# A change to a kernel

A Trainium2 kernel in Tile. Each change is traced through the code before it is run; then its result is given, and at the end why.

## The inputs

From the reference program:

~~~python
D_MODEL = 1024
BATCH = 1
SEQ = 512
DEPTH = 1
MOBA_HEADS = 8
MOBA_HEAD_DIM = 64
MOBA_BLOCK = 256
MOBA_TOPK = 3
MOBA_QCHUNK = 64
SWA_Q_HEADS = 8
SWA_KV_HEADS = 2
SWA_HEAD_DIM = 64
SWA_WINDOW = 128
SWA_BLOCK = 128
MEM_HEADS = 4
MEM_HEAD_DIM = 128
MEM_LEN = 256
NUM_BUCKETS = 32
MAX_EXACT = NUM_BUCKETS // 2
REL_MAX_DISTANCE = 128
N_SELF_HEADS = MOBA_HEADS + SWA_Q_HEADS
FFN_HIDDEN = 2816
CONV_WIDTH = 3
RMS_EPS = 1e-6
MOBA_W = MOBA_HEADS * MOBA_HEAD_DIM
SWA_QW = SWA_Q_HEADS * SWA_HEAD_DIM
SWA_KVW = SWA_KV_HEADS * SWA_HEAD_DIM
MEM_W = MEM_HEADS * MEM_HEAD_DIM
IN_SPLITS = (MOBA_W, MOBA_W, MOBA_W, SWA_QW, SWA_KVW, SWA_KVW, MEM_W, D_MODEL, D_MODEL, D_MODEL)
IN_WIDTH = 3 * MOBA_W + SWA_QW + 2 * SWA_KVW + MEM_W + 3 * D_MODEL
kernel_name = "hybrid_moba_swa_mem_convffn"
_drawn_inputs = setup_inputs
def setup_inputs(seed: int = 0) -> dict:
    key = jax.random.key(seed)
    ks = jax.random.split(key, 20)
    L, D, F = DEPTH, D_MODEL, FFN_HIDDEN
    return {
        "x": _normal(ks[0], (BATCH, SEQ, D), 1.0),
        "mem": _normal(ks[1], (BATCH, MEM_LEN, D), 1.0),
        "norm_mix_pre": 1.0 + _normal(ks[2], (L, D), 0.05),
        "norm_mix_post": 1.0 + _normal(ks[3], (L, D), 0.05),
        "norm_ffn_pre": 1.0 + _normal(ks[4], (L, D), 0.05),
        "norm_ffn_post": 1.0 + _normal(ks[5], (L, D), 0.05),
        "norm_mem": 1.0 + _normal(ks[6], (L, D), 0.05),
        "w_in": _normal(ks[7], (L, D, IN_WIDTH), D ** -0.5),
        "rel_bias": _normal(ks[8], (NUM_BUCKETS, N_SELF_HEADS), 0.3),
        "swa_sinks": _normal(ks[9], (L, SWA_Q_HEADS), 1.0),
        "w_mem_kv": _normal(ks[10], (L, D, 2 * MEM_W), D ** -0.5),
        "w_branch_moba": _normal(ks[11], (L, MOBA_W, D), MOBA_W ** -0.5),
        "w_branch_swa": _normal(ks[12], (L, SWA_QW, D), SWA_QW ** -0.5),
        "w_branch_mem": _normal(ks[13], (L, MEM_W, D), MEM_W ** -0.5),
        "w_out": _normal(ks[14], (L, D, D), D ** -0.5),
        "w_ffn_up": _normal(ks[15], (L, D, 2 * F), D ** -0.5),
        "ffn_conv_w": _normal(ks[16], (L, CONV_WIDTH, 2 * F), CONV_WIDTH ** -0.5),
        "ffn_conv_b": _normal(ks[17], (L, 2 * F), 0.02),
        "w_ffn_down": _normal(ks[18], (L, F, D), F ** -0.5),
    }
def setup_inputs(seed=0):
    import zlib
    import numpy as np
    out = dict(_drawn_inputs(seed))
    spreads = {}
    factors = {'ffn_conv_b': 3.461}
    for name, (base, spread) in spreads.items():
        noise = np.random.default_rng([zlib.crc32(name.encode()), seed]).standard_normal(out[name].shape)
        drawn = base * np.exp(spread * noise) if base else spread * noise
        out[name] = __import__('jax').numpy.asarray(drawn.astype(out[name].dtype))
    for name, factor in factors.items():
        out[name] = (out[name] * factor).astype(out[name].dtype)
    return out
~~~

## The kernel

This version passes the check below.

~~~python
import math
from contextlib import ExitStack
import numpy as np
import concourse.bass as bass
import concourse.tile as tile
from concourse import mybir
from concourse.masks import make_identity
from concourse._compat import with_exitstack
F32 = mybir.dt.float32
F32R = mybir.dt.float32r
AF = mybir.ActivationFunctionType
ALU = mybir.AluOpType
AX = mybir.AxisListType
PSUM = bass.MemoryType.PSUM
DRAM = bass.MemoryType.DRAM
P = 128
SEQ = 512
D = 1024
KD = D // P
TT = SEQ // P
MEM_LEN = 256
FH = 2816
NF = FH // P
EPS = 1e-6
BIG = 1e30
VLEN = 640
LATE = 4
C_QMB, C_KMB, C_VMB, C_QSW, C_KSW, C_QME = 0, 512, 1024, 1536, 2048, 2304
C_GMB, C_GSW, C_GME = 2816, 3840, 4864
@with_exitstack
def tile_hybrid_layer(
    ctx: ExitStack,
    tc: tile.TileContext,
    x, mem, norm_mix_pre, norm_mix_post, norm_ffn_pre, norm_ffn_post, norm_mem,
    w_in, rel_bias, swa_sinks, w_mem_kv, w_branch_moba, w_branch_swa, w_branch_mem,
    w_out, w_ffn_up, ffn_conv_w, ffn_conv_b, w_ffn_down,
    onehot, maskrow, out,
):
    nc = tc.nc
    act, dve, pool, pe, sp = nc.scalar, nc.vector, nc.gpsimd, nc.tensor, nc.sync
    x2, mem2, out2 = x[0], mem[0], out[0]
    win, wkv = w_in[0], w_mem_kv[0]
    cp = ctx.enter_context(tc.tile_pool(name="cp", bufs=1))
    wp = ctx.enter_context(tc.tile_pool(name="wp", bufs=3))
    mp = ctx.enter_context(tc.tile_pool(name="mp", bufs=2))
    pp = ctx.enter_context(tc.tile_pool(name="pp", bufs=2, space=PSUM))
    dr = ctx.enter_context(tc.tile_pool(name="dr", bufs=1, space=DRAM))
    ctx.enter_context(tc.manual_schedule(engines={mybir.EngineType.PE}))
    ap_stack = ExitStack()
    ap = ap_stack.enter_context(tc.tile_pool(name="ap", bufs=2))
    count = [0]
    def T(pool_, shape, dt, tag, bufs=None):
        count[0] += 1
        kw = {} if bufs is None else {"bufs": bufs}
        return pool_.tile(shape, dt, tag=tag, name=f"{tag}_{count[0]}", **kw)
    def PT(tag):
        return T(pp, [P, 512], F32, tag, {"pj": 2, "s": 3, "t": 2, "o": 1}[tag])
    def ring():
        return T(ap, [P, 512], F32R, "r", 23)
    def oring():
        return T(ap, [P, 512], F32R, "oT", 16)
    def tiny(n):
        return T(cp, [P, n], F32, f"tiny{n}", 12)
    def split(hi, lo, src, scale=None, eng=dve):
        if scale is None:
            act.activation(hi, src, AF.Copy)
            eng.tensor_tensor(lo, src, hi.bitcast(F32), op=ALU.subtract)
        else:
            act.activation(hi, src, AF.Copy, scale=scale)
            dve.scalar_tensor_tensor(lo, src, scale, hi.bitcast(F32), op0=ALU.mult, op1=ALU.subtract)
    stream = []
    units = {}
    issued = [0]
    on_pool = {0}
    def issue(upto):
        while issued[0] <= min(upto, len(stream) - 1):
            i = issued[0]
            src, into = stream[i]
            k, c = src.shape[0] // P, src.shape[1]
            raw = T(wp, [P, 1024], F32, "raw", 4)
            view = raw[:].rearrange("p (k c) -> p k c", k=k)
            sp.dma_start(view, src.rearrange("(k p) c -> p k c", p=P))
            if into is None:
                dst = T(wp, [P, 1024], F32R, "whi", 3)[:], T(wp, [P, 1024], F32R, "wlo", 3)[:]
            else:
                dst = into()
            h3, l3 = (a.rearrange("p (k c) -> p k c", k=k) for a in dst)
            split(h3, l3, view, eng=pool if i in on_pool else dve)
            units[i] = (h3, l3)
            issued[0] += 1
    def block(src, into=None):
        stream.append((src, into))
        return len(stream) - 1
    def unit(i):
        issue(i + 1)
        return units[i]
    def mm3(ps, wh, wl, xh, xl, start, stop):
        pe.matmul(ps, wh, xh, start=start, stop=False)
        pe.matmul(ps, wh, xl, start=False, stop=False)
        pe.matmul(ps, wl, xh, start=False, stop=stop)
    def product(idx, c0, act_h, act_l, kc, evac, n=SEQ, every=2):
        u = unit(idx)
        ps = PT("pj")
        for k in range(kc):
            mm3(ps[:, 0:n], u[0][:, k, c0 : c0 + P], u[1][:, k, c0 : c0 + P], act_h(k), act_l(k), k == 0, k == kc - 1)
            if (k + 1) % every == 0:
                if k == kc - 1:
                    evac(ps)
                yield
    class Filler:
        def __init__(self):
            self.tasks = []
            self.at = 0
            self.gen = None
        def add(self, name, *args, **kw):
            self.tasks.append((name, args, kw))
        def step(self, n):
            for _ in range(n):
                for p_ in pending:
                    p_[0] += 1
                while self.at < len(self.tasks):
                    if self.gen is None:
                        _, args, kw = self.tasks[self.at]
                        self.gen = product(*args, **kw)
                    try:
                        next(self.gen)
                        break
                    except StopIteration:
                        self.gen = None
                        self.at += 1
        def until(self, name):
            last = max(i for i, t in enumerate(self.tasks) if t[0] == name)
            while self.at <= last:
                self.step(1)
    fill = Filler()
    pending = []
    def later(f):
        pending.append([0, f])
    def flush(age=2):
        while pending and pending[0][0] >= age:
            pending.pop(0)[1]()
    col = lambda c: block(win[:, c : c + P])
    def merge_blocks(gcol, wb, c2):
        return [col(gcol + (2 * c2 + j) * P) for j in range(2)] + [block(wb[:, c2 * 256 : c2 * 256 + 256])]
    def moba_blocks(pr):
        return [col(c + pr * P) for c in (C_QMB, C_KMB, C_VMB)]
    b_mem = [block(wkv[:, c * P : (c + 1) * P]) for c in range(8)]
    b_qme = [col(C_QME + h * P) for h in range(4)]
    b_ksw, b_vsw = col(C_KSW), col(C_KSW + P)
    b_qsw = [col(C_QSW + pr * P) for pr in range(4)]
    b_gme = [merge_blocks(C_GME, w_branch_mem[0], c2) for c2 in range(4)]
    b_mb = [moba_blocks(0)]
    b_gsw = []
    for pr in range(1, 4):
        b_mb.append(moba_blocks(pr))
        b_gsw.append(merge_blocks(C_GSW, w_branch_swa[0], pr - 1))
    b_gsw.append(merge_blocks(C_GSW, w_branch_swa[0], 3))
    b_gmb = [merge_blocks(C_GMB, w_branch_moba[0], c2) for c2 in range(4)]
    b_out = [[block(w_out[0][k * P : (k + 1) * P, :]) for k in range(KD)] for _ in range(2)]
    b_up = []
    for f in range(NF):
        for c in (f, NF + f):
            b_up.append(block(w_ffn_up[0][:, c * P : (c + 1) * P], (lambda: extra_unit()) if len(b_up) == 2 else None))
    b_down = [block(w_ffn_down[0][k * P : (k + 1) * P, :], None if k < NF - LATE else (lambda k=k: late_unit(k))) for k in range(NF)]
    on_pool.update(b_out[1][1::2] + b_up[0:4:2])
    mem_t = []
    for t in range(2):
        mem_t.append([T(mp, [P, 512], F32, "mx", 8)[:] for _ in range(2)])
        for h in range(2):
            sp.dma_start(mem_t[t][h], mem2[t * P : (t + 1) * P, h * 512 : (h + 1) * 512])
    issue(0)
    gains = T(mp, [P, 512], F32, "gt", 2)
    for j, g in enumerate((norm_mem, norm_mix_pre, norm_ffn_pre)):
        sp.dma_start(gains[8 * j : 8 * j + 8, 0:P], g[0].rearrange("(k p) -> k p", p=P))
    ident = T(cp, [P, P], F32, "ident")
    make_identity(nc, ident)
    mhalf = T(cp, [P, 4], F32, "mhalf")
    pool.memset(mhalf[:], -0.5)
    def root(ss):
        v, r = tiny(1), tiny(1)
        dve.scalar_tensor_tensor(v[:], ss[:, 0:1], EPS, ss[:, 1:2], op0=ALU.add, op1=ALU.add)
        pool.tensor_tensor(r[:], v[:], mhalf[:, 0:1], op=ALU.pow)
        return r
    def rstd(halves):
        ss = tiny(2)
        junk = [T(mp, [P, 512], F32, "o", 3) for _ in range(2)]
        act.activation(junk[0][:], halves[0], AF.Square, scale=1.0 / math.sqrt(D), accum_out=ss[:, 0:1])
        dve.scalar_tensor_tensor(junk[1][:], halves[1], 1.0 / D, halves[1], op0=ALU.mult, op1=ALU.mult, accum_out=ss[:, 1:2])
        return root(ss)
    def norm_rows(halves):
        r = rstd(halves)
        for h in halves:
            dve.tensor_scalar(h, h, r[:], None, op0=ALU.mult)
    def transposed(rows, k, tag, hi, lo, gcol):
        ps = PT(tag)
        n = len(rows) * P
        for t, halves in enumerate(rows):
            pe.transpose(ps[:, t * P : (t + 1) * P], halves[k // 4][:, (k % 4) * P : (k % 4 + 1) * P], ident[:])
        split(hi, lo, ps[:, 0:n], gam[:, gcol + k : gcol + k + 1])
    psg = PT("t")
    pe.transpose(psg[:, 0:24], gains[0:24, 0:P], ident[0:24, 0:24])
    gam = T(cp, [P, 24], F32, "gam")
    dve.tensor_copy(gam[:], psg[:, 0:24])
    crow = ffn_conv_w.rearrange("l t (c p) -> (l t c) p", p=P)
    brow = ffn_conv_b.rearrange("l (c p) -> (l c) p", p=P)
    ra, rb_ = T(mp, [P, 512], F32, "op", 2), T(mp, [P, 512], F32, "gt", 2)
    sp.dma_start(ra[:, 0:P], crow[0:P, :])
    sp.dma_start(rb_[0:4, 0:P], crow[P:132, :])
    sp.dma_start(rb_[4:48, 0:P], brow)
    psc = PT("t")
    pe.transpose(psc[:, 0:P], ra[:, 0:P], ident[:])
    pe.transpose(psc[:, P:176], rb_[0:48, 0:P], ident[0:48, 0:48])
    conv = T(cp, [P, 176], F32, "conv")
    dve.tensor_copy(conv[:], psc[:, 0:176])
    for t in range(2):
        norm_rows(mem_t[t])
    memT = [oring() for _ in range(KD)]
    mem_h = lambda k: memT[k][:, 0:MEM_LEN]
    mem_l = lambda k: memT[k][:, MEM_LEN:SEQ]
    k_me, v_me = {}, {}
    def keep_k_me(h):
        def f(ps):
            kt = ring()
            split(kt[:, 0:MEM_LEN], kt[:, MEM_LEN:SEQ], ps[:, 0:MEM_LEN])
            k_me[h] = kt
        return f
    def keep_v_me(h):
        def f(ps):
            vs = T(mp, [P, 512], F32, "o", 3)
            act.activation(vs[:, 0:MEM_LEN], ps[:, 0:MEM_LEN], AF.Copy)
            def turn():
                pt = PT("t")
                for b in range(2):
                    pe.transpose(pt[:, b * P : (b + 1) * P], vs[:, b * P : (b + 1) * P], ident[:])
                vt = ring()
                split(vt[:, 0:MEM_LEN], vt[:, MEM_LEN:SEQ], pt[:, 0:MEM_LEN])
                v_me[h] = vt
            later(turn)
        return f
    mem_turn = lambda k: transposed(mem_t, k, "ststs"[k % 5], mem_h(k), mem_l(k), 0)
    for h in range(4):
        fill.add(f"kme{h}", b_mem[h], 0, mem_h, mem_l, KD, keep_k_me(h), n=MEM_LEN, every=2 if h else 1)
    for k in range(5):
        mem_turn(k)
    for k in range(5, KD):
        fill.step(1)
        mem_turn(k)
    fill.until("kme0")
    issue(3)
    x_t = []
    for t in range(TT):
        if t < 2:
            x_t.append([T(mp, [P, 512], F32, "mx", 8)[:] for _ in range(2)])
        else:
            xt = T(mp, [P, 1280], F32, "P", 2)
            x_t.append([xt[:, 0:512], xt[:, 512:1024]])
        for h in range(2):
            sp.dma_start(x_t[t][h], x2[t * P : (t + 1) * P, h * 512 : (h + 1) * 512])
    for h in range(4):
        fill.add(f"vme{h}", b_mem[4 + h], 0, mem_h, mem_l, KD, keep_v_me(h), n=MEM_LEN)
    for t in range(TT):
        fill.until(f"kme{t}")
        norm_rows(x_t[t])
    hTh = T(mp, [P, KD, SEQ], F32R, "hT", 2)
    hTl = T(mp, [P, KD, SEQ], F32R, "hT", 2)
    for h in range(4):
        fill.step(2)
        flush()
        transposed(x_t, 2 * h, "s", hTh[:, 2 * h, :], hTl[:, 2 * h, :], 8)
        fill.until(f"vme{h}")
        transposed(x_t, 2 * h + 1, "s", hTh[:, 2 * h + 1, :], hTl[:, 2 * h + 1, :], 8)
    h_h = lambda k: hTh[:, k, :]
    h_l = lambda k: hTl[:, k, :]
    oh = T(mp, [P, 1280], F32, "P", 2)
    sp.dma_start(oh[:, 0:VLEN], onehot)
    rb = T(mp, [P, 512], F32, "o", 3)
    pool.memset(rb[:, 0:P], 0.0)
    sp.dma_start(rb[0:32, 0:16], rel_bias)
    mrow = T(mp, [P, 1280], F32, "P", 2)
    sp.dma_start(mrow[0:16, 0:VLEN], maskrow)
    sink = T(cp, [P, 8], F32, "sink")
    nsink = T(cp, [P, 8], F32, "nsink")
    sp.dma_start(sink[:], bass.AP(tensor=swa_sinks.tensor, offset=swa_sinks.offset, ap=[[0, P], [1, 8]]))
    bvec = dr.tile([16, VLEN], F32, name="bvec")
    def bias_rows():
        for c0, c1 in ((0, 512), (512, VLEN)):
            ps = PT("t")
            pe.matmul(ps[:, 0 : c1 - c0], rb[:, 0:P], oh[:, c0:c1], start=True, stop=True)
            dve.scalar_tensor_tensor(mrow[0:16, c0:c1], ps[0:16, 0 : c1 - c0], -1.0, mrow[0:16, c0:c1], op0=ALU.mult, op1=ALU.add)
        sp.dma_start(bvec[:], mrow[0:16, 0:VLEN])
    bias_tiles = {}
    def bias_tile(head):
        n = 512 if head < 8 else 256
        tb = T(ap, [P, 512], F32, "tb", 2)
        sp.dma_start(tb[:, 0:n], bass.AP(tensor=bvec.tensor, offset=bvec.offset + head * VLEN, ap=[[1, P], [1, n]]))
        bias_tiles[head] = tb
    got = {}
    def q_pair(name):
        def f(ps):
            qa, qb = ring(), ring()
            for q, s, o in ((qa, 0, 64), (qb, 64, 0)):
                act.activation(q[s : s + 64], ps[s : s + 64], AF.Copy, scale=-0.125)
                dve.scalar_tensor_tensor(q[o : o + 64], ps[s : s + 64], -0.125, q[s : s + 64].bitcast(F32), op0=ALU.mult, op1=ALU.subtract)
            got[name] = (qa, qb)
        return f
    def k_pair(name):
        def f(ps):
            res = []
            pr_ = ps[:, ::-1]
            for s, o in ((0, 64), (64, 0)):
                kh, kl = ring(), ring()
                act.activation(kh[s : s + 64], pr_[s : s + 64], AF.Copy)
                dve.tensor_tensor(kl[s : s + 64], pr_[s : s + 64], kh[s : s + 64].bitcast(F32), op=ALU.subtract)
                act.activation(kh[o : o + 64], kh[s : s + 64].bitcast(F32), AF.Copy)
                dve.tensor_copy(kl[o : o + 64], kl[s : s + 64].bitcast(F32))
                res.append((kh, kl))
            got[name] = res
        return f
    def v_pair(name):
        def f(ps):
            vs = T(mp, [P, 512], F32, "o", 3)
            act.activation(vs[:], ps[:, ::-1], AF.Copy)
            def turn():
                pt = PT("t")
                for b in range(TT):
                    pe.transpose(pt[:, b * P : (b + 1) * P], vs[:, b * P : (b + 1) * P], ident[:])
                p3 = pt[:].rearrange("p (b c) -> p b c", b=TT)
                res = []
                for j in range(2):
                    v3 = ring()[:].rearrange("p (b c) -> p b c", b=TT)
                    split(v3[:, :, 0:64], v3[:, :, 64:128], p3[:, :, j * 64 : (j + 1) * 64])
                    res.append(v3)
                got[name] = res
            later(turn)
        return f
    def normalize(pt_, offs, sums):
        rc = tiny(4)
        dve.reciprocal(rc[:], sums[:])
        for i, (o, n) in enumerate(offs):
            dve.tensor_scalar(pt_[:, o : o + n], pt_[:, o : o + n], rc[:, i : i + 1], None, op0=ALU.mult)
    def transpose_out(blocks):
        n = len(blocks) * P
        ps = PT("t")
        for i, b in enumerate(blocks):
            pe.transpose(ps[:, i * P : (i + 1) * P], b, ident[:])
        hi = T(ap, [P, 512], F32R, "pt", 5)
        lo = T(ap, [P, 512], F32R, "pt", 5)
        split(hi[:, 0:n], lo[:, 0:n], ps[:, 0:n])
        return hi, lo
    def pv(po, v3, b, o0, pair, m0, n, first=False, last=False):
        pe.matmul(po[:, o0 : o0 + n], v3[:, 3 - b, :], pair[0][:, m0 : m0 + n], start=first, stop=False, skip_group_check=True)
        pe.matmul(po[:, o0 : o0 + n], v3[:, 3 - b, :], pair[1][:, m0 : m0 + n], start=False, stop=last, skip_group_check=True)
    def o_half(po, opair, s):
        tmp = T(mp, [P, 512], F32, "o", 3)
        act.activation(tmp[0:64], po[64:128], AF.Copy)
        dve.tensor_tensor(opair[s : s + 64], po[0:64], tmp[0:64], op=ALU.add)
    def o_split(src):
        oh_, ol_ = oring(), oring()
        split(oh_[:], ol_[:], src)
        return oh_, ol_
    def self_scores(q, kk, i, k0, n, tb, dst, limit, mn, sm):
        ps = PT("s")
        for j in range(2):
            pe.matmul(ps[:, 0:n], q[:, i * P : (i + 1) * P], kk[j][:, k0 : k0 + n], start=j == 0, stop=j == 1)
        dve.tensor_tensor_reduce(dst, ps[:, 0:n], tb[:, 0:n], 1.0, limit, ALU.add, ALU.min, mn[:, i : i + 1])
        act.activation(dst, dst, AF.Exp, bias=mn[:, i : i + 1], scale=-1.0, accum_out=sm[:, i : i + 1])
    def moba_head(head, q, kk, v3, opair, s0):
        offs = [(0, 128), (128, 256), (384, 384), (768, 512)]
        p_ = T(mp, [P, 1280], F32, "P", 2)
        mn, sm = tiny(4), tiny(4)
        blk = lambda i, b: p_[:, offs[i][0] + (i - b) * P : offs[i][0] + (i - b + 1) * P]
        def score(i):
            o, n = offs[i]
            self_scores(q, kk, i, 512 - n, n, bias_tiles[head], p_[:, o : o + n], 3e38, mn, sm)
        for i in (3, 2, 1):
            score(i)
        yield
        score(0)
        normalize(p_, offs, sm)
        yield
        t0 = transpose_out([blk(i, 0) for i in range(4)])
        t1 = transpose_out([blk(1, 1), blk(2, 1), blk(3, 1), blk(3, 3)])
        yield
        po = PT("o")
        pv(po, v3, 0, 0, t0, 0, 512, first=True)
        t2 = transpose_out([blk(2, 2), blk(3, 2)])
        pv(po, v3, 1, 128, t1, 0, 384)
        pv(po, v3, 3, 384, t1, 384, 128)
        yield
        pv(po, v3, 2, 256, t2, 0, 256, last=True)
        o_half(po, opair, s0)
        yield
    def swa_head(head, q, kk, v3, opair, s0):
        offs = [(0, 128), (128, 256), (384, 256), (640, 256)]
        p_ = T(mp, [P, 1280], F32, "P", 2)
        mn, sm, es = tiny(4), tiny(4), tiny(4)
        blk = lambda i, b: p_[:, offs[i][0] + (i - b) * P : offs[i][0] + (i - b + 1) * P]
        def score(i):
            o, n = offs[i]
            self_scores(q, kk, i, (3 - i) * P, n, bias_tiles[8 + head], p_[:, o : o + n], nsink[:, head : head + 1], mn, sm)
        for i in (3, 2, 1):
            score(i)
        yield
        score(0)
        act.activation(es[:], mn[:], AF.Exp, bias=sink[:, head : head + 1])
        dve.tensor_tensor(sm[:], sm[:], es[:], op=ALU.add)
        normalize(p_, offs, sm)
        yield
        t0 = transpose_out([blk(0, 0), blk(1, 0), blk(2, 2), blk(3, 2)])
        t1 = transpose_out([blk(1, 1), blk(2, 1), blk(3, 3)])
        yield
        po = PT("o")
        pv(po, v3, 0, 0, t0, 0, 256, first=True)
        pv(po, v3, 2, 256, t0, 256, 256)
        pv(po, v3, 1, 128, t1, 0, 256)
        pv(po, v3, 3, 384, t1, 256, 128, last=True)
        o_half(po, opair, s0)
        yield
    def mem_head(q, kt, vt, out_):
        qh, ql = q
        p_ = T(mp, [P, 1280], F32, "P", 2)
        mn, sm = tiny(4), tiny(4)
        for g in range(2):
            ps = PT("s")
            for j in range(2):
                isl = slice((2 * g + j) * P, (2 * g + j + 1) * P)
                dst = ps[:, j * 256 : (j + 1) * 256]
                pe.matmul(dst, qh[:, isl], kt[:, 0:256], start=True, stop=False)
                pe.matmul(dst, qh[:, isl], kt[:, 256:512], start=False, stop=False)
                pe.matmul(dst, ql[:, isl], kt[:, 0:256], start=False, stop=True)
            dve.tensor_reduce(mn[:, 2 * g : 2 * g + 2], ps[:].rearrange("p (a b) -> p a b", a=2), axis=AX.X, op=ALU.min)
            for j in range(2):
                i = 2 * g + j
                act.activation(p_[:, i * 256 : (i + 1) * 256], ps[:, j * 256 : (j + 1) * 256], AF.Exp, bias=mn[:, i : i + 1], scale=-1.0, accum_out=sm[:, i : i + 1])
            yield
        normalize(p_, [(i * 256, 256) for i in range(4)], sm)
        pts = [transpose_out([p_[:, i * 256 + b * P : i * 256 + (b + 1) * P] for i in range(4)]) for b in range(2)]
        yield
        po = PT("o")
        for b in range(2):
            mm3(po[:], vt[:, b * P : (b + 1) * P], vt[:, 256 + b * P : 256 + (b + 1) * P], pts[b][0][:], pts[b][1][:], b == 0, b == 1)
        out_.append(o_split(po[:]))
        yield
    def drive(gen, steps):
        for n in steps:
            next(gen)
            fill.step(n)
            flush()
        assert next(gen, None) is None
    merged, mT, gates = [], [], {}
    def add_merge(branch, c2, blocks, oT):
        def gate(j):
            def f(ps):
                g = T(mp, [P, 512], F32, "gt", 2)
                act.activation(g[:], ps[:], AF.Tanh, scale=0.5)
                gates[j] = g
            return f
        def mix(j):
            def f(ps):
                g, c = gates[j], 2 * c2 + j
                if branch == 0:
                    m = T(mp, [P, 512], F32, "mx", 8)
                    merged.append(m)
                    dve.scalar_tensor_tensor(m[:], g[:], 1.0, ps[:], op0=ALU.add, op1=ALU.mult)
                else:
                    dve.scalar_tensor_tensor(g[:], g[:], 1.0, ps[:], op0=ALU.add, op1=ALU.mult)
                    pool.tensor_tensor(merged[c][:], merged[c][:], g[:], op=ALU.add)
                if branch == 2:
                    mh, ml = ring(), ring()
                    split(mh[:], ml[:], merged[c][:], 0.5)
                    mT.append((mh, ml))
            return f
        for j in range(2):
            fill.add(f"gate{branch}_{2 * c2 + j}", blocks[j], 0, h_h, h_l, KD, gate(j))
        for j in range(2):
            fill.add(f"mix{branch}_{2 * c2 + j}", blocks[2], j * P, lambda k: oT[k][0][:], lambda k: oT[k][1][:], 4, mix(j))
    o_me, o_sw, o_mb = [], [], []
    def q_mem(h):
        def f(ps):
            qh, ql = ring(), ring()
            split(qh[:], ql[:], ps[:], -1.0 / math.sqrt(128.0))
            got[f"qme{h}"] = (qh, ql)
        return f
    add = lambda name, idx, evac: fill.add(name, idx, 0, h_h, h_l, KD, evac)
    for h in range(4):
        add(f"qme{h}", b_qme[h], q_mem(h))
    add("ksw", b_ksw, k_pair("ksw"))
    add("vsw", b_vsw, v_pair("vsw"))
    for pr in range(4):
        add(f"qsw{pr}", b_qsw[pr], q_pair(f"qsw{pr}"))
    fill.until("qme0")
    flush(0)
    bias_rows()
    for h in range(4):
        fill.until(f"qme{h}")
        drive(mem_head(got[f"qme{h}"], k_me[h], v_me[h], o_me), (2, 3, 2, 1))
    bias_tile(8)
    dve.tensor_scalar(nsink[:], sink[:], -1.0, None, op0=ALU.mult)
    for c2 in range(4):
        add_merge(0, c2, b_gme[c2], o_me)
    def add_moba(pr):
        for nm, idx, kind in zip("qkv", b_mb[pr], (q_pair, k_pair, v_pair)):
            add(f"{nm}mb{pr}", idx, kind(f"{nm}mb{pr}"))
    add_moba(0)
    for pr in range(4):
        fill.until(f"qsw{pr}")
        flush(0)
        opair = T(mp, [P, 512], F32, "op", 2)
        for j in range(2):
            h = 2 * pr + j
            bias_tile(8 + h + 1 if h < 7 else 0)
            drive(swa_head(h, got[f"qsw{pr}"][j], got["ksw"][h // 4], got["vsw"][h // 4], opair, 64 * j), (2, 3, 2, 0))
        o_sw.append(o_split(opair[:]))
    for pr in range(1, 4):
        add_moba(pr)
        add_merge(1, pr - 1, b_gsw[pr - 1], o_sw)
    add_merge(1, 3, b_gsw[3], o_sw)
    for c2 in range(4):
        add_merge(2, c2, b_gmb[c2], o_mb)
    for pr in range(4):
        fill.until(f"vmb{pr}")
        if len(pending):
            fill.step(2)
        flush(0)
        opair = T(mp, [P, 512], F32, "op", 2)
        for j in range(2):
            h = 2 * pr + j
            if h < 7:
                bias_tile(h + 1)
            drive(moba_head(h, got[f"qmb{pr}"][j], got[f"kmb{pr}"][j], got[f"vmb{pr}"][j], opair, 64 * j), (2, 3, 2, 1, 0))
        o_mb.append(o_split(opair[:]))
    fill.until("mix2_7")
    gpost = [T(ap, [P, 512], F32, "tb", 2) for _ in range(2)]
    for h in range(2):
        sp.dma_start(gpost[h][:], bass.AP(tensor=norm_mix_post.tensor, offset=norm_mix_post.offset + h * 512, ap=[[0, P], [1, 512]]))
    x1 = {}
    h1l = T(mp, [P, KD, SEQ], F32R, "hT", 2)
    h1h = T(mp, [P, KD, SEQ], F32R, "hT", 2)
    for t in range(TT):
        x1[t] = [T(mp, [P, 512], F32, "mx", 8) for _ in range(2)]
        for h in range(2):
            sp.dma_start(x1[t][h][:], x2[t * P : (t + 1) * P, h * 512 : (h + 1) * 512])
    def post_norm(banks, gain):
        ss = tiny(2)
        ys = []
        for h in range(2):
            junk = T(mp, [P, 512], F32, "o", 3)
            act.activation(junk[:], banks[h][:], AF.Square, scale=1.0 / math.sqrt(D), accum_out=ss[:, h : h + 1])
            y = T(mp, [P, 512], F32, "gt" if h else "op", 2)
            dve.tensor_tensor(y[:], banks[h][:], gain[h][:], op=ALU.mult)
            ys.append(y)
        return root(ss), ys
    def mix_norm(t, banks):
        r, ys = post_norm(banks, gpost)
        for h in range(2):
            dve.scalar_tensor_tensor(x1[t][h][:], ys[h][:], r[:], x1[t][h][:], op0=ALU.mult, op1=ALU.add)
        r2 = rstd([a[:] for a in x1[t]])
        for h in range(2):
            dve.tensor_scalar(ys[h][:], x1[t][h][:], r2[:], None, op0=ALU.mult)
        return [y[:] for y in ys]
    def h1_turn(half, rows, k, tag):
        c = slice(half * 256, half * 256 + 256)
        transposed(rows, k, tag, h1h[:, k, c], h1l[:, k, c], 16)
    def out_block(banks, half, k, t, u):
        for h in range(2):
            a = slice((2 * half + t) * P, (2 * half + t + 1) * P)
            mh, ml = mT[k]
            wh, wl = u[0][:, 0, h * 512 : (h + 1) * 512], u[1][:, 0, h * 512 : (h + 1) * 512]
            st, end = k == 0, k == KD - 1
            pe.matmul(banks[t][h][:], mh[:, a], wh, start=st, stop=False)
            pe.matmul(banks[t][h][:], mh[:, a], wl, start=False, stop=False)
            pe.matmul(banks[t][h][:], ml[:, a], wh, start=False, stop=end)
            if turns and half == 1 and k >= KD - 2:
                turns.pop(0)()
    rows, turns = {}, []
    for half, tags in ((0, ("ss", "tt")), (1, (("pj", "pj"), "so"))):
        banks = [[PT(tg) for tg in tags[t]] for t in range(2)]
        late = []
        for k in range(KD):
            u = unit(b_out[half][k])
            out_block(banks, half, k, 0, u)
            if k < KD - 2:
                out_block(banks, half, k, 1, u)
            else:
                late.append((k, u))
        rows[half] = [mix_norm(2 * half, banks[0])]
        for k, u in late:
            out_block(banks, half, k, 1, u)
        rows[half].append(mix_norm(2 * half + 1, banks[1]))
        turns = [(lambda k=k: h1_turn(0, rows[0], k, "t")) for k in range(KD)]
    extra = [T(mp, [P, 1280], F32R, "P", 2) for _ in range(2)]
    extra_unit = lambda: tuple(e[:, 0:1024] for e in extra)
    early = {}
    for i in range(3):
        ps = PT("pj" if i < 2 else "s")
        u = unit(b_up[i])
        for k in range(KD):
            mm3(ps[:, 0:256], u[0][:, k], u[1][:, k], h1h[:, k, 0:256], h1l[:, k, 0:256], k == 0, k == KD - 1)
        early[i] = (ps, u)
    turn1 = lambda k: h1_turn(1, rows[1], k, "tstso"[k % 5])
    for k in range(5):
        turn1(k)
    ap_stack.close()
    fp = ctx.enter_context(tc.tile_pool(name="fp", bufs=2))
    gT = T(fp, [P, NF, SEQ], F32, "gT", 1)
    def conv_tile(i):
        f, val = i // 2, i % 2
        ch = f + NF * val
        if i in early:
            ps, u = early[i]
            issue(b_up[i] + 1)
            a = 256
        else:
            u = unit(b_up[i])
            ps = PT("pj")
            a = 0
        for k in range(KD):
            mm3(ps[:, a:512], u[0][:, k], u[1][:, k], h1h[:, k, a:512], h1l[:, k, a:512], k == 0, k == KD - 1)
            if i == 0 and k + 5 < KD:
                turn1(k + 5)
        c = T(fp, [P, 512], F32, "c", 4)
        act.activation(c[:], ps[:], AF.Identity, scale=conv[:, 88 + ch : 89 + ch], bias=conv[:, 132 + ch : 133 + ch])
        dve.scalar_tensor_tensor(c[:, 1:512], ps[:, 0:511], conv[:, 44 + ch : 45 + ch], c[:, 1:512], op0=ALU.mult, op1=ALU.add)
        dve.scalar_tensor_tensor(c[:, 2:512], ps[:, 0:510], conv[:, ch : ch + 1], c[:, 2:512], op0=ALU.mult, op1=ALU.add)
        return c
    for f in range(NF):
        cg = conv_tile(2 * f)
        act.activation(cg[:], cg[:], AF.Gelu_apprx_tanh)
        cv = conv_tile(2 * f + 1)
        pool.tensor_tensor(gT[:, f, :], cg[:], cv[:], op=ALU.mult)
    gffn = [T(fp, [P, 512], F32, "gffn", 2) for _ in range(2)]
    for h in range(2):
        sp.dma_start(gffn[h][:], bass.AP(tensor=norm_ffn_post.tensor, offset=norm_ffn_post.offset + h * 512, ap=[[0, P], [1, 512]]))
    order = (2, 3, 0, 1)
    dtag = {2: "ss", 3: "tt", 0: "so", 1: ("pj", "pj")}
    bank = {t: [PT(tg) for tg in dtag[t]] for t in order}
    late_w = []
    def late_unit(k):
        if not late_w:
            late_w.extend(T(mp, [P, KD, SEQ], F32R, "hT", 2) for _ in range(2))
        q = 2 * (k - (NF - LATE))
        return tuple(w_[:, q : q + 2, :].rearrange("p a c -> p (a c)") for w_ in late_w)
    def down(k, t, h, u, gh, gl):
        a = slice(t * P, (t + 1) * P)
        st, end = k == 0, k == NF - 1
        wh, wl = u[0][:, 0, h * 512 : (h + 1) * 512], u[1][:, 0, h * 512 : (h + 1) * 512]
        pe.matmul(bank[t][h][:], gh[:, a], wh, start=st, stop=False)
        pe.matmul(bank[t][h][:], gh[:, a], wl, start=False, stop=False)
        pe.matmul(bank[t][h][:], gl[:, a], wh, start=False, stop=end)
    late = []
    for k in range(NF):
        gh, gl = T(fp, [P, 512], F32R, "gh", LATE + 1), T(fp, [P, 512], F32R, "gl", LATE + 1)
        split(gh[:], gl[:], gT[:, k, :])
        u = unit(b_down[k])
        if k < NF - LATE:
            for t in order:
                for h in range(2):
                    down(k, t, h, u, gh, gl)
        else:
            late.append((k, u, gh, gl))
    for t in order:
        for h in range(2):
            for k, u, gh, gl in late:
                down(k, t, h, u, gh, gl)
        r, ys = post_norm(bank[t], gffn)
        for h in range(2):
            y = ys[h]
            dve.scalar_tensor_tensor(y[:], y[:], r[:], x1[t][h][:], op0=ALU.mult, op1=ALU.add)
            (sp if h else act).dma_start(out2[t * P : (t + 1) * P, h * 512 : (h + 1) * 512], y[:])
_INS = ["x", "mem", "norm_mix_pre", "norm_mix_post", "norm_ffn_pre", "norm_ffn_post", "norm_mem",
        "w_in", "rel_bias", "swa_sinks", "w_mem_kv", "w_branch_moba", "w_branch_swa", "w_branch_mem",
        "w_out", "w_ffn_up", "ffn_conv_w", "ffn_conv_b", "w_ffn_down"]
_OUTS = [((1, 512, 1024), "float32")]
def _shape_constants():
    c = np.arange(VLEN)
    dist = c - 127
    n = np.maximum(dist, 0)
    nf = np.maximum(n, 1).astype(np.float32)
    large = 16 + (np.log(nf / np.float32(16)) / np.float32(math.log(8.0)) * np.float32(16)).astype(np.int32)
    bucket = np.where(n < 16, n, np.minimum(large, 31))
    onehot = np.zeros((P, VLEN), np.float32)
    onehot[bucket, c] = 1.0
    mask = np.zeros((16, VLEN), np.float32)
    mask[:, dist < 0] = BIG
    mask[8:, dist >= 128] = BIG
    return {"onehot": onehot, "maskrow": mask}
def kernel(**inputs):
    import concourse.bacc as _bacc
    from concourse.bass_utils import run_bass_kernel_spmd as _run
    nc = _bacc.Bacc("TRN2", target_bir_lowering=False, num_devices=1)
    arrays, args = {}, []
    given = {n: np.ascontiguousarray(inputs[n]) for n in _INS}
    given.update(_shape_constants())
    for name, a in given.items():
        arrays[f"in_{name}_dram"] = a
        args.append(nc.dram_tensor(f"in_{name}_dram", a.shape, mybir.dt.from_np(a.dtype), kind="ExternalInput").ap())
    for i, (shape, dtype) in enumerate(_OUTS):
        args.append(nc.dram_tensor(f"out_{i}_dram", shape, mybir.dt.from_np(np.dtype(dtype)), kind="ExternalOutput").ap())
    with tile.TileContext(nc, schedule_with_timeline_sim=True) as tc:
        tile_hybrid_layer(tc, *args)
    r = _run(nc, [arrays], core_ids=[0])
    return r.results[0]["out_0_dram"]
~~~

## The check

Each version is built for the chip and then run in the instruction-level simulator with its race detector on. The run must end, and the outputs must be finite and agree with the reference within bounds. A version can fail by a data race, a semaphore race, a deadlock, NaN or inf, wrong values, a read of memory that it has not written, or a refusal by the build. The simulator fills memory that was never written with NaN and refuses most reads of bytes that still belong to an earlier tile. Tile gives a tile its slot at its first write; tiles of one tag take their slots in the order in which the code first writes them, while other ready work may be reordered; a deadlock over slots is found when the kernel is built.

## Change 1, to the kernel above

~~~diff
--- before.py
+++ after.py
@@ -229,7 +229,7 @@
             vs = T(mp, [P, 512], F32, "o", 3)
             act.activation(vs[:, 0:MEM_LEN], ps[:, 0:MEM_LEN], AF.Copy)
             def turn():
-                pt = PT("t")
+                pt = PT("s")
                 for b in range(2):
                     pe.transpose(pt[:, b * P : (b + 1) * P], vs[:, b * P : (b + 1) * P], ident[:])
                 vt = ring()
@@ -321,7 +321,7 @@
             vs = T(mp, [P, 512], F32, "o", 3)
             act.activation(vs[:], ps[:, ::-1], AF.Copy)
             def turn():
-                pt = PT("t")
+                pt = PT("s")
                 for b in range(TT):
                     pe.transpose(pt[:, b * P : (b + 1) * P], vs[:, b * P : (b + 1) * P], ident[:])
                 p3 = pt[:].rearrange("p (b c) -> p b c", b=TT)
@@ -490,9 +490,10 @@
         add(f"qsw{pr}", b_qsw[pr], q_pair(f"qsw{pr}"))
     fill.until("qme0")
     flush(0)
-    bias_rows()
     for h in range(4):
         fill.until(f"qme{h}")
+        if h == 1:
+            bias_rows()
         drive(mem_head(got[f"qme{h}"], k_me[h], v_me[h], o_me), (2, 3, 2, 1))
     bias_tile(8)
     dve.tensor_scalar(nsink[:], sink[:], -1.0, None, op0=ALU.mult)
@@ -546,10 +547,12 @@
         for h in range(2):
             junk = T(mp, [P, 512], F32, "o", 3)
             act.activation(junk[:], banks[h][:], AF.Square, scale=1.0 / math.sqrt(D), accum_out=ss[:, h : h + 1])
+            if h:
+                r = root(ss)
             y = T(mp, [P, 512], F32, "gt" if h else "op", 2)
             dve.tensor_tensor(y[:], banks[h][:], gain[h][:], op=ALU.mult)
             ys.append(y)
-        return root(ss), ys
+        return r, ys
     def mix_norm(t, banks):
         r, ys = post_norm(banks, gpost)
         for h in range(2):
@@ -570,7 +573,7 @@
             pe.matmul(banks[t][h][:], mh[:, a], wh, start=st, stop=False)
             pe.matmul(banks[t][h][:], mh[:, a], wl, start=False, stop=False)
             pe.matmul(banks[t][h][:], ml[:, a], wh, start=False, stop=end)
-            if turns and half == 1 and k >= KD - 2:
+            if turns and half == 1 and k + t >= KD - 1:
                 turns.pop(0)()
     rows, turns = {}, []
     for half, tags in ((0, ("ss", "tt")), (1, (("pj", "pj"), "so"))):
@@ -590,6 +593,8 @@
         turns = [(lambda k=k: h1_turn(0, rows[0], k, "t")) for k in range(KD)]
     extra = [T(mp, [P, 1280], F32R, "P", 2) for _ in range(2)]
     extra_unit = lambda: tuple(e[:, 0:1024] for e in extra)
+    while turns:
+        turns.pop(0)()
     early = {}
     for i in range(3):
         ps = PT("pj" if i < 2 else "s")
~~~

### Trace

1. The hunks in order.
 - `keep_v_me.turn`: PSUM tag of `pt` moves from "t" (2 banks) to "s" (3 banks).
 - `v_pair.turn`: the same move, with four transposes into `pt`.
 - `bias_rows()` moves from just before the memory-head loop to inside it, at `h == 1`. It touches `rb` (tag "o"), `oh` and `mrow` (tag "P", 2 slots), two PSUM "t" tiles and the DRAM tile `bvec`.
 - `post_norm`: `root(ss)` is traced after the second Square and before the second `y`; `ss`, `v`, `r` are `tiny` tiles.
 - `out_block`: the turn condition becomes `k + t >= KD - 1`, so fewer `h1_turn` calls run inside half 1.
 - A new `while turns: turns.pop(0)()` stands after `extra_unit`; it touches `rows[0]` (tags "op" and "gt"), PSUM "t", and `h1h`/`h1l` columns 0:256.

2. The "s" turns. Could a turn wait for an "s" bank whose release needs a later TensorE instruction? Every "s" tile near a flush is a `transposed` target, read by `split`, or a score tile, read by the reduce and exps in `mem_head` or by `tensor_tensor_reduce` in `self_scores`. Those readers are on ScalarE and VectorE and need no later matmul of their own. `pt` is read by one or two `split` calls in the same turn. Three banks rotate over such short lives. Total PSUM is still 2+3+2+1 = 8 banks, as `PT` sets them. The flush times depend on `fill.step` counts, which these hunks leave alone, so `ring()` allocations also keep their order. This closes for the two turns.

3. Where does `bias_rows()` now fall? `product` with `every=2` over `KD` = 8 yields four times. `fill.until("qme0")` needs a fifth step to advance `at`, and that step also runs the first quarter of qme1. At `h = 0`, `drive(mem_head(...), (2, 3, 2, 1))` runs all of memory head 0 with eight fill steps: the remaining three of qme1, four of qme2, one of qme3. Only then, at `h == 1`, `fill.until("qme1")` returns immediately and `bias_rows()` is traced. So all instructions of head 0 precede the bias matmuls in the code.

4. Does `rb` survive the delay? Its tag "o" has three slots. The next "o" tile is `vs` of vsw, reached only in head 1's fill steps (qme3's last three, ksw's four, one of vsw), after `bias_rows()`. So "o" is not under new pressure from this move.

5. Do `oh` and `mrow` survive? Tag "P" has `bufs=2`. Its tiles by first write are:
 - `x_t[2]` and `x_t[3]`, from `xt = T(mp, [P, 1280], F32, "P", 2)`, slots 0 and 1;
 - `oh`, by `sp.dma_start(oh[:, 0:VLEN], onehot)`, in a slot freed by the x tiles;
 - `mrow`, by `sp.dma_start(mrow[0:16, 0:VLEN], maskrow)`, in the other;
 - then `p_` of `mem_head` for h = 0.
 The x tiles are last read by the `transposed(x_t, ...)` calls, all traced earlier, so `oh` and `mrow` do get their slots.

6. Question: who frees a slot for `p_` of head 0? Its first write is `act.activation(p_[:, i * 256 : (i + 1) * 256], ... AF.Exp ...)`. Both slots are held by `oh` and `mrow`.
 `oh` is released only after its last accessor, the matmul `pe.matmul(ps[:, 0 : c1 - c0], rb[:, 0:P], oh[:, c0:c1], start=True, stop=True)` in `bias_rows`.
 `mrow` is released only after `sp.dma_start(bvec[:], mrow[0:16, 0:VLEN])`, which needs the `scalar_tensor_tensor` that reads those same matmuls.
 Before the change `bias_rows()` preceded head 0, so both releases came first. Now they are traced after it.

7. Can the bias matmuls run ahead of head 0's dependent work? The kernel enters `tc.manual_schedule(engines={mybir.EngineType.PE})`, so TensorE keeps the written order. Head 0 contains `pts = [transpose_out([p_[:, i * 256 + b * P : ...`, four transposes per block that read `p_`.
 Those transposes need `normalize(p_, ...)`, which needs the Exps, which need a "P" slot. The bias matmuls stand behind the transposes in TensorE order.
 A second, independent line gives the same order: `transpose_out` takes `PT("t")`, and `bias_rows` takes `PT("t")` afterwards. Tiles of one tag are first written in code order, so the bias "t" tiles follow the head-0 "t" tiles even if TensorE were free to move work.

8. The cycle is then: Exp of head 0 waits for a "P" slot; that slot waits for the bias matmul on `oh` (or for the `mrow` store behind it); the bias matmul waits for the head-0 transposes; the transposes wait for the Exp. No third "P" slot exists to break it. It holds on every schedule, with two slots and five tiles as counted. The slot allocation during the build meets it.

9. `post_norm`. Is `ss` complete at `root(ss)`? Column 0 is written at h = 0 and column 1 by the h = 1 Square directly above `r = root(ss)`. Both are traced first, and `r` is returned after the loop ends, so it is always bound. Sound.

10. `out_block` count in half 1. With t = 0 only k = 7 satisfies the test, giving two turns (h = 0, 1). The late calls with t = 1 at k = 6 and 7 give four. Six of eight are popped. Does the new `while` run just two more? No: the last line of the half loop, `turns = [(lambda k=k: h1_turn(0, rows[0], k, "t")) for k in range(KD)]`, runs again after half 1 and rebuilds all eight. The `while` therefore repeats k = 0..7 from `rows[0]`.

11. Does that repetition do harm? It rewrites `h1h`/`h1l` columns 0:256 with the same values, before `early` reads them, so all eight k are written. `rows[0]` holds the two "op" and two "gt" slots for longer, and the `ys` of `rows[1]` must wait for them. The repeated turns need only `rows[0]`, `ident` and "t" banks, while the half 1 sums go to "pj", "s" and "o" banks. The TensorE work of the turns does not read `rows[1]`, so no cycle through TensorE shows. At most this costs time.

12. Weighing. The turn tags and `post_norm` close, and the repeated turns are redundant but consistent. The moved `bias_rows()` leaves `oh` and `mrow` live in both "P" slots while head 0 needs a third tile of that tag, with the releasing matmul behind head 0's own transposes. This comes first in the program and is certain. The forecast is a slot deadlock found when the kernel is built.

Verdict before the run: it deadlocks (chance of passing: 3 in 100).

### Result

The version deadlocked.

~~~text
DeadlockException: Deadlock detected!
Tile P_142_650 (needed by I-661, InstActivation from kernel.py::434) is waiting for a slot of tag 'P' of pool 'mp' (bufs=2); all of that tag's slots are held by P_125_585, P_127_590.
Tile whi_179_832 (needed by I-834, InstActivation from kernel.py::66) is waiting for a slot of tag 'whi' of pool 'wp' (bufs=3); all of that tag's slots are held by whi_137_633, whi_150_697, whi_166_767.
Tile raw_236_1107 (needed by I-1108, InstDMACopy from kernel.py::82) is waiting for a slot of tag 'raw' of pool 'wp' (bufs=4); all of that tag's slots are held by raw_178_830, raw_196_908, raw_206_964, raw_225_1047.
If the tiles on a line above must be live at the same time, raise bufs= for their tag or give some of them another tag.
  line 704, in kernel: with tile.TileContext(nc, schedule_with_timeline_sim=True) as tc:
~~~

## Trying a fix

Step 8 found this cycle. `P_142_650`, head 0's `p_`, waits at I-661, its Exp; the holders `P_125_585` and `P_127_590` are `oh` and `mrow`. The `whi` and `raw` lines follow from the halt. `bias_rows()` must precede head 0, hence `h == 0`.

~~~diff
--- before.py
+++ after.py
@@ -493,5 +493,5 @@
     for h in range(4):
         fill.until(f"qme{h}")
-        if h == 1:
+        if h == 0:
             bias_rows()
         drive(mem_head(got[f"qme{h}"], k_me[h], v_me[h], o_me), (2, 3, 2, 1))
~~~

With `h == 0` the bias matmuls and the `bvec` store are traced after `fill.until("qme0")` and `flush(0)`, before head 0, so both "P" slots come free without its transposes. No tile is added. The remaining risk is the eight repeated turns, which hold the two "op" and two "gt" slots longer; they read only `rows[0]` and precede `early` on TensorE, so no second cycle shows. A pass is likely. Chance of passing: 90 in 100.

The patched version passed the check.

The run confirms that the deadlock goes with `h == 0`; it was not run on a chip. The patch cures the fault, but gives up the delayed `bias_rows()`: at `h == 0` the call `fill.until(f"qme{h}")` has nothing left to run, so `bias_rows()` falls where it stood before the change. "must precede head 0" is too strong: a third "P" slot, or other tags for `oh` and `mrow`, could keep it, space unchecked. "they read only `rows[0]`" is false: `transposed` also reads `ident` and `gam`. "the eight repeated turns" is false too: six turns were popped in half 1, so the `while` runs k = 0..5 a second time and k = 6 and 7 for the first time. The kept hunks passed together; none was tested alone.

## Why change 1 failed

Tile frees a slot only after its tile's last accessor, and first writes of one tag follow code order. So every last read of a slot's holder has to be able to run without the next tile that needs that slot. `tc.manual_schedule(engines={mybir.EngineType.PE})` makes the written order of TensorE part of that condition. Before the change the call stood ahead of the head loop, so the last uses of `oh` and `mrow` did not stand behind work that needs a `p_`.

On a chip. The build stops while the instructions are being ordered, so no program exists and nothing reaches a chip.

The trace in hindsight. The forecast was right. Steps 6 to 8 decided it, and they hold.

Step 4 is false where it places `vs` of vsw in head 1's fill steps: those run only the first quarter of vsw, and `product` calls `evac`, which makes `vs`, at the fourth quarter, in head 2's fill steps. That is still after `bias_rows()`, so the step's conclusion stands.

Step 2 is false where it says that the readers of the "s" tiles need no later matmul: head 0's Exps read such tiles, and by step 8 they need a "P" slot that only the later bias matmuls free. With the call ahead of head 0 this need is gone.

Steps 10 to 12 are false where they call all eight turns of the `while` repeated, rewritten or redundant. Only k = 0..5 are; k = 6 and 7 run there for the first time, and `early` needs their columns. Step 11 also leaves out `gam` where it lists all that the turns need. Neither point makes a cycle.

The patched version keeps the two turn tags, the `post_norm` order and the added `while turns`, so its pass agrees with the conclusions of steps 2, 9 and 11.

To carry over. When a call that holds the last uses of tiles is moved later, count the slots of those tiles' tag and the tiles of that tag that are first written in between. If one of these finds no free slot, check whether the releasing instruction has to wait for work on it, through data, through an engine whose order is fixed, or through the order of first writes of another tag.
